# Key tiling of the forgetting-attention value product: aligned 128-key chunks with a 16-key tail, the flat value spill that feeds them, and the interleave pacing

A Trainium2 kernel in Tile, reviewed for correctness before it was run.

## The reference

~~~python
import math
import jax, jax.numpy as jnp
from jax import lax
import numpy as np
D_MODEL = 1024
BATCH = 1
SEQ = 1024
DEPTH = 1
HEAD_DIM = 64
N_META = 16
BLOCK = 128
NEG_INF = -1e30
SWA_WINDOW = 128
SWA_Q_HEADS = 8
SWA_KV_HEADS = 2
SWA_GROUP = SWA_Q_HEADS // SWA_KV_HEADS
FOX_HEADS = 8
LRU_WIDTH = D_MODEL // 2
LRU_BLOCKS = 8
LRU_BLOCK_DIM = LRU_WIDTH // LRU_BLOCKS
CONV_WIDTH = 4
LRU_C = 8.0
REL_BUCKETS = 32
REL_MAX_DIST = 128
D_FF = ((-(-8 * D_MODEL // 3)) + 255) // 256 * 256
N_BRANCH = 3
SPLIT_SIZES = (
    SWA_Q_HEADS * HEAD_DIM,
    SWA_KV_HEADS * HEAD_DIM,
    SWA_KV_HEADS * HEAD_DIM,
    FOX_HEADS * HEAD_DIM,
    FOX_HEADS * HEAD_DIM,
    FOX_HEADS * HEAD_DIM,
    FOX_HEADS,
    LRU_WIDTH,
    LRU_WIDTH,
    N_BRANCH * D_MODEL,
)
IN_COLS = sum(SPLIT_SIZES)
kernel_name = "hybrid_swa_fox_rglru_block"
def rms_norm(x, g, eps=1e-6):
    xf = x.astype(jnp.float32)
    y = xf * lax.rsqrt(jnp.mean(xf * xf, axis=-1, keepdims=True) + eps)
    return (y * g.astype(jnp.float32)).astype(x.dtype)
def pad_left(a, n):
    return jnp.pad(a, [(0, 0), (n, 0)] + [(0, 0)] * (a.ndim - 2))
def t5_bucket(dist):
    max_exact = REL_BUCKETS // 2
    d = jnp.maximum(dist, 0)
    scaled = jnp.log(jnp.maximum(d, 1).astype(jnp.float32) / max_exact) / math.log(REL_MAX_DIST / max_exact)
    large = jnp.minimum(max_exact + (scaled * (REL_BUCKETS - max_exact)).astype(jnp.int32), REL_BUCKETS - 1)
    return jnp.where(d < max_exact, d, large)
def swa_sink_attention(q, k, v, sinks, rel_table, n_pad):
    b, tp, _, dh = q.shape
    nb = tp // BLOCK
    qb = q.reshape(b, nb, BLOCK, SWA_KV_HEADS, SWA_GROUP, dh)
    def band(a):
        a = a.reshape(b, nb, BLOCK, SWA_KV_HEADS, dh)
        prev = jnp.pad(a, ((0, 0), (1, 0), (0, 0), (0, 0), (0, 0)))[:, :-1]
        return jnp.concatenate([prev, a], axis=2)
    k_band, v_band = band(k), band(v)
    s = jnp.einsum('bnqhgd,bnkhd->bnhgqk', qb, k_band).astype(jnp.float32) * (dh ** -0.5)
    q_idx = jnp.arange(BLOCK)[:, None]
    k_idx = jnp.arange(2 * BLOCK)[None, :]
    dist = q_idx + BLOCK - k_idx
    bias = rel_table.astype(jnp.float32)[t5_bucket(dist)]
    bias = bias.transpose(2, 0, 1).reshape(SWA_KV_HEADS, SWA_GROUP, BLOCK, 2 * BLOCK)
    key_abs = (jnp.arange(nb)[:, None] - 1) * BLOCK + k_idx
    mask = ((dist >= 0) & (dist < SWA_WINDOW))[None] & (key_abs >= n_pad)[:, None, :]
    s = jnp.where(mask[None, :, None, None], s + bias, NEG_INF)
    sink = sinks.astype(jnp.float32).reshape(SWA_KV_HEADS, SWA_GROUP)[None, None, :, :, None, None]
    m = jnp.maximum(jnp.max(s, axis=-1, keepdims=True), sink)
    p = jnp.exp(s - m)
    denom = jnp.sum(p, axis=-1, keepdims=True) + jnp.exp(sink - m)
    p = (p / denom).astype(v.dtype)
    o = jnp.einsum('bnhgqk,bnkhd->bnqhgd', p, v_band)
    return o.reshape(b, tp, SWA_Q_HEADS * dh)
def forgetting_attention(q, k, v, log_f, n_pad):
    b, tp, h, dh = q.shape
    nb = tp // BLOCK
    cum = jnp.cumsum(log_f, axis=1).transpose(0, 2, 1)
    k_pos = jnp.arange(tp)
    qb = q.reshape(b, nb, BLOCK, h, dh).transpose(1, 0, 2, 3, 4)
    cb = cum.reshape(b, h, nb, BLOCK).transpose(2, 0, 1, 3)
    def one_block(args):
        qi, ci, n = args
        s = jnp.einsum('bqhd,bkhd->bhqk', qi, k).astype(jnp.float32) * (dh ** -0.5)
        s = s + ci[..., :, None] - cum[:, :, None, :]
        q_pos = n * BLOCK + jnp.arange(BLOCK)
        mask = (k_pos[None, :] <= q_pos[:, None]) & (k_pos >= n_pad)[None, :]
        s = jnp.where(mask, s, NEG_INF)
        p = jax.nn.softmax(s, axis=-1).astype(v.dtype)
        return jnp.einsum('bhqk,bkhd->bqhd', p, v)
    o = lax.map(one_block, (qb, cb, jnp.arange(nb)))
    return o.transpose(1, 0, 2, 3, 4).reshape(b, tp, h * dh)
def causal_depthwise_conv(x, w, bias):
    t = x.shape[1]
    xp = jnp.pad(x, ((0, 0), (CONV_WIDTH - 1, 0), (0, 0)))
    out = xp[:, 0:t] * w[0]
    for i in range(1, CONV_WIDTH):
        out = out + xp[:, i:i + t] * w[i]
    return out + bias
def rg_lru(x, w_r, b_r, w_i, b_i, lam):
    b, t, c = x.shape
    xb = x.reshape(b, t, LRU_BLOCKS, LRU_BLOCK_DIM)
    r = jax.nn.sigmoid(jnp.einsum('bthi,hij->bthj', xb, w_r).reshape(b, t, c).astype(jnp.float32) + b_r)
    gi = jax.nn.sigmoid(jnp.einsum('bthi,hij->bthj', xb, w_i).reshape(b, t, c).astype(jnp.float32) + b_i)
    log_a = LRU_C * r * jax.nn.log_sigmoid(lam.astype(jnp.float32))
    a = jnp.exp(log_a)
    inp = jnp.sqrt(-jnp.expm1(2.0 * log_a)) * (gi * x.astype(jnp.float32))
    def combine(left, right):
        a1, b1 = left
        a2, b2 = right
        return a1 * a2, a2 * b1 + b2
    _, h = lax.associative_scan(combine, (a, inp), axis=1)
    return h.astype(x.dtype)
def setup_inputs(seed: int = 0) -> dict:
    key = jax.random.key(seed)
    ks = jax.random.split(key, 24)
    f32 = jnp.float32
    nrm = lambda k, shape, scale: jax.random.normal(k, shape, f32) * scale
    u = jax.random.uniform(ks[10], (DEPTH, LRU_WIDTH), f32, 0.9, 0.999)
    a0 = u ** (1.0 / LRU_C)
    return {
        "x": nrm(ks[0], (BATCH, SEQ, D_MODEL), 1.0),
        "meta_tokens": nrm(ks[1], (N_META, D_MODEL), 1.0),
        "rel_bias_table": nrm(ks[2], (REL_BUCKETS, SWA_Q_HEADS), 0.5),
        "norm_mix": 1.0 + nrm(ks[3], (DEPTH, D_MODEL), 0.02),
        "w_in": nrm(ks[4], (DEPTH, D_MODEL, IN_COLS), D_MODEL ** -0.5),
        "swa_sinks": nrm(ks[5], (DEPTH, SWA_Q_HEADS), 0.5),
        "fox_forget_bias": 2.0 + 3.0 * jax.random.uniform(ks[6], (DEPTH, FOX_HEADS), f32),
        "conv_w": nrm(ks[7], (DEPTH, CONV_WIDTH, LRU_WIDTH), CONV_WIDTH ** -0.5),
        "conv_b": nrm(ks[8], (DEPTH, LRU_WIDTH), 0.02),
        "lru_w_r": nrm(ks[9], (DEPTH, LRU_BLOCKS, LRU_BLOCK_DIM, LRU_BLOCK_DIM), LRU_BLOCK_DIM ** -0.5),
        "lru_b_r": nrm(ks[11], (DEPTH, LRU_WIDTH), 0.02),
        "lru_w_i": nrm(ks[12], (DEPTH, LRU_BLOCKS, LRU_BLOCK_DIM, LRU_BLOCK_DIM), LRU_BLOCK_DIM ** -0.5),
        "lru_b_i": nrm(ks[13], (DEPTH, LRU_WIDTH), 0.02),
        "lru_lambda": jnp.log(a0) - jnp.log1p(-a0),
        "w_branch": nrm(ks[14], (DEPTH, N_BRANCH, LRU_WIDTH, D_MODEL), LRU_WIDTH ** -0.5),
        "w_out": nrm(ks[15], (DEPTH, D_MODEL, D_MODEL), D_MODEL ** -0.5),
        "norm_ffn": 1.0 + nrm(ks[16], (DEPTH, D_MODEL), 0.02),
        "w_ffn_in": nrm(ks[17], (DEPTH, D_MODEL, 2 * D_FF), D_MODEL ** -0.5),
        "w_ffn_out": nrm(ks[18], (DEPTH, D_FF, D_MODEL), D_FF ** -0.5),
        "norm_final": 1.0 + nrm(ks[19], (D_MODEL,), 0.02),
    }
def reference(x, meta_tokens, rel_bias_table, norm_mix, w_in, swa_sinks, fox_forget_bias, conv_w, conv_b,
              lru_w_r, lru_b_r, lru_w_i, lru_b_i, lru_lambda, w_branch, w_out, norm_ffn, w_ffn_in,
              w_ffn_out, norm_final):
    b = x.shape[0]
    meta = jnp.broadcast_to(meta_tokens.astype(x.dtype)[None], (b, N_META, D_MODEL))
    h = jnp.concatenate([meta, x], axis=1)
    t = h.shape[1]
    n_pad = (-t) % BLOCK
    split_points = [int(p) for p in np.cumsum(SPLIT_SIZES)[:-1]]
    for l in range(DEPTH):
        u = rms_norm(h, norm_mix[l])
        proj = u @ w_in[l]
        qa, ka, va, qf, kf, vf, fl, xc, yc, gates = jnp.split(proj, split_points, axis=-1)
        o_a = swa_sink_attention(
            pad_left(qa.reshape(b, t, SWA_Q_HEADS, HEAD_DIM), n_pad),
            pad_left(ka.reshape(b, t, SWA_KV_HEADS, HEAD_DIM), n_pad),
            pad_left(va.reshape(b, t, SWA_KV_HEADS, HEAD_DIM), n_pad),
            swa_sinks[l], rel_bias_table, n_pad)[:, n_pad:]
        log_f = jax.nn.log_sigmoid(fl.astype(jnp.float32) + fox_forget_bias[l].astype(jnp.float32))
        o_f = forgetting_attention(
            pad_left(qf.reshape(b, t, FOX_HEADS, HEAD_DIM), n_pad),
            pad_left(kf.reshape(b, t, FOX_HEADS, HEAD_DIM), n_pad),
            pad_left(vf.reshape(b, t, FOX_HEADS, HEAD_DIM), n_pad),
            pad_left(log_f, n_pad), n_pad)[:, n_pad:]
        xc = causal_depthwise_conv(xc, conv_w[l], conv_b[l])
        o_c = rg_lru(xc, lru_w_r[l], lru_b_r[l], lru_w_i[l], lru_b_i[l], lru_lambda[l]) * jax.nn.gelu(yc)
        g = jax.nn.sigmoid(gates).reshape(b, t, N_BRANCH, D_MODEL)
        merged = (g[:, :, 0] * (o_a @ w_branch[l, 0])
                  + g[:, :, 1] * (o_f @ w_branch[l, 1])
                  + g[:, :, 2] * (o_c @ w_branch[l, 2]))
        h = h + merged @ w_out[l]
        u = rms_norm(h, norm_ffn[l])
        gate_ff, up_ff = jnp.split(u @ w_ffn_in[l], 2, axis=-1)
        h = h + (jax.nn.silu(gate_ff) * up_ff) @ w_ffn_out[l]
    return rms_norm(h, norm_final)[:, N_META:]
_drawn_inputs = setup_inputs
def setup_inputs(seed=0):
    import zlib
    import numpy as np
    out = dict(_drawn_inputs(seed))
    spreads = {}
    factors = {'norm_mix': 6.586,
     'swa_sinks': 8.0,
     'lru_b_r': 23.992,
     'lru_b_i': 21.561,
     'norm_ffn': 15.717,
     'norm_final': 8.028,
     'rel_bias_table': 3.207,
     'conv_b': 3.552}
    for name, (base, spread) in spreads.items():
        noise = np.random.default_rng([zlib.crc32(name.encode()), seed]).standard_normal(out[name].shape)
        drawn = base * np.exp(spread * noise) if base else spread * noise
        out[name] = __import__('jax').numpy.asarray(drawn.astype(out[name].dtype))
    for name, factor in factors.items():
        out[name] = (out[name] * factor).astype(out[name].dtype)
    return out
~~~

## The kernel before

This version passed the check below.

Parts that the change does not touch are left out, as marked.

~~~python
import math
from contextlib import ExitStack
import concourse.bass as bass
import concourse.tile as tile
from concourse import mybir
from concourse.masks import make_identity
from concourse._compat import with_exitstack
F32 = mybir.dt.float32
F32R = mybir.dt.float32r
AF = mybir.ActivationFunctionType
ALU = mybir.AluOpType
PSUM = bass.MemoryType.PSUM
DRAM = bass.MemoryType.DRAM
P = 128
D = 1024
KT = D // P
NM = 16
S = 1024
T = NM + S
NB = S // P
W0 = NM + 512
WS = 576
LINE = 512
LEAD = LINE // 4 - NM
DFF = 2816
NF = DFF // P
NEG = -1e30
EPS = 1e-6
SCALE = 0.125
QA, KA, QF, KF, XC, YC, GT = 0, 4, 5, 9, 13, 17, 21
P_CW, P_CB, P_BR, P_BI, P_LM, P_NF = 0, 16, 20, 24, 28, 32
LRU_GAP = 3500.0
GAPS = (850.0, 480.0)
CREDIT = 8
LAG = 2
FOX_PIECES = [[144], [272], [400], [272, 256], [272, 384], [400, 384], [400, 512], [272, 384, 384]]
def f32(ap):
    return ap.bitcast(F32)
@with_exitstack
def hybrid_block(ctx, tc, h_in, w_in, w_v0, w_v1, w_bd, par, rows, gains, relt, onehot,
                 maskrow, cmask, w_br, w_out, w_fi, w_fo, out):
    nc = tc.nc
    act, dve, pool, pe = nc.scalar, nc.vector, nc.gpsimd, nc.tensor
    def dma(dst, src):
        nc.sync.dma_start(f32(dst) if dst.dtype == F32R else dst, f32(src) if src.dtype == F32R else src)
    def pad(pool, n):
        pool.tile([P, n // 4], F32, name=f"pad{uid[0]}")
        uid[0] += 1
    uid = [0]
    cp = ctx.enter_context(tc.tile_pool(name="const", bufs=1, side="left"))
    wp = ctx.enter_context(tc.tile_pool(name="wstream", bufs=2, side="left"))
    zp = ctx.enter_context(tc.tile_pool(name="z", bufs=2, side="left"))
    edge = ctx.enter_context(tc.tile_pool(name="edge", bufs=1, side="right"))
# ... lines 54 to 56 left out
    up = ctxu.enter_context(tc.tile_pool(name="u", bufs=4, side="left"))
    ctx1 = ctx.enter_context(ExitStack())
    pp = ctx.enter_context(tc.tile_pool(name="psum", bufs=1, space=PSUM))
    dp = ctx.enter_context(tc.tile_pool(name="dram", bufs=1, space=DRAM))
# ... lines 61 to 63 left out
    def bank(tag, bufs, label):
        return pp.tile([P, 512], F32, tag=tag, bufs=bufs, name=nm(tag + label))
    mm_bank = lambda label="": bank("mm", 3, label)
    sc_bank = lambda label="": bank("sc", 2, label)
    tr_bank = lambda label="": bank("tr", 2, label)
    o_bank = lambda label="": bank("ob", 1, label)
    epst = cp.tile([P, 1], F32, name="epst")
    dve.memset(epst, EPS)
    warm = cp.tile([P, 1], F32, name="warm")
    act.activation(warm, epst, AF.Sqrt)
    ident = cp.tile([P, P], F32, name="ident")
    make_identity(nc, ident)
    cmt = cp.tile([P, P], F32, name="cmt")
    part = cp.tile([P, 40], F32, name="part")
    rowt = cp.tile([P, 16], F32, name="rowt")
    nsink = cp.tile([P, 8], F32, name="nsink")
    zall = cp.tile([P, 9, 8], F32, name="zall")
    lsc = cp.tile([P, 2, 4], F32, name="lsc")
    gz = dp.tile([24, P, S], F32, name="gz")
    vs = dp.tile([9, P, 10, P], F32, name="vs")
    osp = dp.tile([3, 2, 4, P, S], F32, name="osp")
    h1s = dp.tile([8, P, D], F32, name="h1s")
    cums = dp.tile([8, T], F32, name="cums")
    bts = dp.tile([8, 383], F32, name="bts")
    bss = dp.tile([P, 8, 383], F32, name="bss")
    def split(hi, lo, src, scale=None, pin=False):
        if scale is None:
            a = act.activation(hi, src, AF.Copy)
            i = dve.tensor_tensor(lo, src, f32(hi), ALU.subtract)
            if pin:
                tc.keep_in_program_order(i)
        else:
            a = act.activation(hi, src, AF.Copy, scale=scale)
            i = dve.scalar_tensor_tensor(lo, src, scale, f32(hi), ALU.mult, ALU.subtract)
        return a.ins, i.ins
    def load_w(src, n, pl=None, tag="w", bufs=None, lo_on_pool=False):
        pl = pl or wp
        kw = {} if bufs is None else dict(bufs=bufs)
        if n == D:
            raw = wp.tile([P, n], F32, tag="wr", name=nm("wr"))
        else:
            raw = pl.tile([P, n], F32, tag=tag + "r", name=nm(tag + "r"), **kw)
        dma(raw, src)
        hi = pl.tile([P, n], F32R, tag=tag + "h", name=nm(tag + "h"), **kw)
        lo = pl.tile([P, n], F32R, tag=tag + "l", name=nm(tag + "l"), **kw)
        if lo_on_pool:
            act.activation(hi, raw, AF.Copy)
            pool.tensor_tensor(lo, raw, f32(hi), ALU.subtract)
        else:
            split(hi, lo, raw)
        return hi, lo
    def mm3(ps, terms, first=True):
        n = 3 * len(terms)
        cost = ps.shape[-1] / 2.4 + 3
        i = 0
        for ah, al, bh, bl in terms:
            for a, b in ((ah, bh), (ah, bl), (al, bh)):
                pe.matmul(ps, a, b, start=first and i == 0, stop=i == n - 1, skip_group_check=not first)
                i += 1
            yield 3 * cost
# ... lines 124 to 126 left out
    def log_sigmoid(dst, z, pl, shape):
        e, s, s2, a = (pl.tile(shape, F32, name=nm("ls")) for _ in range(4))
        dve.scalar_tensor_tensor(e, z, -1.0, z, ALU.mult, ALU.min)
        act.activation(e, e, AF.Exp)
        dve.tensor_scalar(s, e, 2.0, None, ALU.add)
# ... lines 132 to 138 left out
        dve.tensor_tensor(a, a, s, ALU.mult)
        dve.tensor_scalar(s, z, 0.0, None, ALU.min)
        dve.scalar_tensor_tensor(dst, a, -2.0, s, ALU.mult, ALU.add)
    def rstd_from(q, n):
        e = cp.tile([P, 1], F32, tag="re", bufs=4, name=nm("re"))
        r = cp.tile([P, 1], F32, tag="rs", bufs=4, name=nm("rs"))
        first = q[:n, 0:1]
        if q.shape[-1] > 2:
            tc.keep_in_program_order(dve.tensor_tensor(r[:n], first, q[:n, 1:2], ALU.add))
            first = r[:n]
# ... lines 149 to 152 left out
    def rstd_of(x, n, junk):
        q = cp.tile([P, 2], F32, tag="sq2", bufs=4, name=nm("sq"))
# ... lines 155 to 159 left out
    def to_feature_major(xg, n, uh, ul, off):
        for half in range(2):
            pt = tr_bank()
            for i in range(4):
                k = 4 * half + i
                pe.transpose(pt[:, i * P:i * P + n], xg[:n, k * P:(k + 1) * P], ident[:n, :n])
            src = pt.rearrange("p (i q) -> p i q", i=4)[:, :, :n]
            ks = slice(4 * half, 4 * half + 4)
            split(uh[:, ks, off:off + n], ul[:, ks, off:off + n], src)
    def u_tile(c, a):
        if c:
            return up.tile([P, KT, 512], F32R, tag="u1", bufs=2, name=f"u{a}1")
        t = up.tile([P, LEAD + KT * WS + NM], F32R, tag="u0", bufs=2, name=f"u{a}0")
# ... lines 173 to 175 left out
    FULL = ((0, 0, 272, 0), (0, 272, 256, 272), (1, 0, 512, 528))
    REAL = ((0, NM, 512, 0), (1, 0, 512, 512))
    def proj_chunk(j, w, chunk, sink):
        c, off, n, t0 = chunk
        ps = mm_bank(f"_w{j}")
        yield from mm3(ps[:, :n], [(w[0][:, k * P:(k + 1) * P], w[1][:, k * P:(k + 1) * P],
                                    uh[c][:, k, off:off + n], ul[c][:, k, off:off + n]) for k in range(KT)])
        sink(ps, n, t0)
    def proj(j, chunks, sink, w=None):
        w = w or load_w(w_in[j], D)
# ... lines 186 to 188 left out
    def drive(main, side, gap):
        more = True
        def step():
            nonlocal more
# ... lines 193 to 198 left out
        for key in side:
            while key is not None and key not in done and more:
                credit = min(credit + step(), CREDIT * gap())
            assert key is None or key in done, key
            while more and credit < gap():
# ... lines 204 to 208 left out
    def x_sinks(pl, m):
        xr = pl.tile([P, 3 + T], F32, tag="xr", bufs=4, name=nm("xr"))
        y = pl.tile([P, S], F32, tag="y", bufs=4, name=nm("y"))
        pool.memset(xr[:, 0:3], 0.0)
        lru_in[m] = (xr, y)
        def xsink(ps, n, t0):
            act.activation(xr[:, 3 + t0:3 + t0 + n], ps[:, :n], AF.Copy)
        def ysink(ps, n, t0):
            act.activation(y[:, t0:t0 + n], ps[:, :n], AF.Copy)
        return xsink, ysink
    ra = ctx1.enter_context(tc.tile_pool(name="ra", bufs=1, side="right", reuse_waits="tile"))
    pad(ra, 128)
    with tc.tile_pool(name="r0", bufs=1, side="right", reuse_waits="tile") as r0:
        gbc = r0.tile([P, D], F32, name="gbc")
        def rows_of(t):
            return (NM, 0) if t == 0 else (P, NM + (t - 1) * P)
        def load_x(t):
            n, t0 = rows_of(t)
            xt = r0.tile([P, D], F32, tag="xt", bufs=4, name=nm("xt"))
            dma(xt[:n], h_in[t0:t0 + n])
            return xt
        def norm_in(t, xt):
            to_feature_major(*normed(t, xt))
        def normed(t, xt):
            n, t0 = rows_of(t)
            c, off = (0, t0) if t0 < W0 else (1, t0 - W0)
            xg = r0.tile([P, D], F32, tag="xg", bufs=3, name=nm("xg"))
            q = cp.tile([P, 1], F32, tag="sq", bufs=4, name=nm("sq"))
# ... lines 237 to 243 left out
        dma(gbc, gains[0:1].partition_broadcast(P))
        xts.append(load_x(2))
        n0, n1 = normed(0, xts[0]), normed(1, xts[1])
        to_feature_major(*n1)
# ... lines 248 to 251 left out
        rt = r0.tile([32, 8], F32, name="rt")
        oh = r0.tile([32, 383], F32, name="oh")
        mr = r0.tile([8, 383], F32, name="mr")
# ... lines 255 to 257 left out
        pb = sc_bank()
        pe.matmul(pb[:8, :383], rt, oh, start=True, stop=True)
        dve.tensor_tensor(mr, pb[:8, :383], mr, ALU.add)
        sinks = [x_sinks(ra, m) for m in range(2)]
        wx = [load_w(w_in[XC + m], D, r0, f"x{m}", lo_on_pool=True) for m in range(2)]
        xs34 = [load_x(t) for t in (3, 4)]
        n34 = [normed(t, xs34[t - 3]) for t in (3, 4)]
# ... lines 265 to 271 left out
        xs56 = [load_x(t) for t in (5, 6)]
        wy = [load_w(w_in[YC + m], D, lo_on_pool=True) for m in range(2)]
        for t in range(5, 7):
            norm_in(t, xs56[t - 5])
# ... lines 276 to 283 left out
        bb = r0.tile([P, 8, 383], F32, name="bb")
# ... lines 285 to 291 left out
    r1 = ctx1.enter_context(tc.tile_pool(name="r1", bufs=1, side="right", reuse_waits="tile"))
    def lru(m, bdh, bdl):
# ... lines 294 to 296 left out
        def t1(tag, dt=F32):
            return r1.tile([P, T], dt, tag=tag, bufs=1, name=nm(tag))
# ... lines 299 to 312 left out
        for dst, gi, b in ((r, 0, P_BR), (g, 1, P_BI)):
            col = slice((2 * m + gi) * P, (2 * m + gi + 1) * P)
            for t0, n in ((0, 272), (272, 256), (528, 512)):
                ps = sc_bank()
                run(mm3(ps[:, :n], [(bdh[:, col], bdl[:, col], xh[:, t0:t0 + n], xl[:, t0:t0 + n])]))
                act.activation(dst[:, t0:t0 + n], ps[:, :n], AF.Sigmoid, bias=pc(b))
                yield None
        w = t1("q")
# ... lines 321 to 329 left out
        dve.tensor_tensor_scan(hs, r, g, 0.0, ALU.mult, ALU.add)
        dve.scalar_tensor_tensor(y, hs[:, NM:T], 0.5, y, ALU.mult, ALU.mult)
        yield None
        ch, cl = t1("xh", F32R), t1("xl", F32R)
# ... lines 334 to 346 left out
    def lru_main():
# ... lines 348 to 354 left out
        lf = rv.tile([P, 9, 8], F32, name="lf")
        log_sigmoid(lf[:, 1:9], zall[:, 1:9], rv, [P, 8, 8])
        log_sigmoid(lf[:NM, 0], zall[:NM, 0], rv, [NM, 8])
        yield from proj(XC + 3, FULL, xs)
        yield from proj(YC + 3, REAL, ys)
        done.add(("lru", 3))
        cum = rv.tile([8, T], F32, name="cum")
        one = rv.tile([8, 1], F32, name="one")
        pool.memset(one, 1.0)
        for t in range(9):
            n = NM if t == 0 else P
            t0 = 0 if t == 0 else NM + (t - 1) * P
            pt = tr_bank()
            pe.transpose(pt[:8, :n], lf[:n, t], ident[:n, :n])
            dve.tensor_scalar(cum[:, t0:t0 + n], pt[:8, :n], -1.0, None, ALU.mult)
            yield 100
        dve.tensor_tensor_scan(cum, one.to_broadcast([8, T]), cum, 0.0, ALU.mult, ALU.add)
        dma(cums, cum)
        yield from values(0, w_v0, 320)
    def values(i, src, ncol):
        vh = rv.tile([P, KT, ncol], F32R, tag="vh", bufs=1, name=nm("vh"))
        vl = rv.tile([P, KT, ncol], F32R, tag="vl", bufs=1, name=nm("vl"))
        for k in range(0, KT, 2):
            raw = wp.tile([P, 2 * ncol], F32, tag="wr", name=nm("wr"))
            dma(raw, src[:, k * ncol:(k + 2) * ncol])
            split(vh[:, k:k + 2], vl[:, k:k + 2], raw.rearrange("p (k c) -> p k c", k=2))
        for t in range(9):
            n = NM if t == 0 else P
            t0 = 0 if t == 0 else NM + (t - 1) * P
            c, off = (0, t0) if t0 < W0 else (1, t0 - W0)
            ps = mm_bank(f"_v{t}")
            if t == 0:
                for k in range(KT):
                    for a, b in ((meta[:, k], vh), (meta[:, k, :NM], vl)):
                        pe.matmul(ps[:a.shape[-1], :ncol], a, b[:, k], start=k == 0 and b is vh, stop=k == KT - 1,
                                  skip_group_check=True)
                    yield 2 * (ncol / 2.4 + 3)
                low = rv.tile([NM, ncol], F32, tag="low", bufs=1, name=nm("low"))
                act.activation(low, ps[32:32 + NM, :ncol], AF.Copy)
                dve.tensor_tensor(low, ps[:NM, :ncol], low, ALU.add)
                ps = low
            else:
                yield from mm3(ps[:, :ncol], [(uh[c][:, k, off:off + P], ul[c][:, k, off:off + P],
                                               vh[:, k], vl[:, k]) for k in range(KT)])
            st = rv.tile([P, 5, 2, 64], F32R, tag="vst", bufs=2, name=nm("vst"))
            split(st[:n, :, 0], st[:n, :, 1], ps[:n, :320].rearrange("p (h d) -> p h d", h=5))
            dma(vs[t, :n, 5 * i:5 * i + 5], st[:n].rearrange("p h a d -> p h (a d)"))
            if ncol > 320:
                dve.tensor_tensor(zall[:n, t], ps[:n, 320:328], rowt[:n, 8:16], ALU.add)
    with tc.tile_pool(name="rv", bufs=1, side="right", reuse_waits="tile") as rv:
        meta = rv.tile([P, KT, 32 + NM], F32R, name="meta")
        for i, x in enumerate((uh[0], uh[0], ul[0])):
            act.activation(meta[:, :, i * NM:i * NM + NM], x[:, :, :NM], AF.Copy)
        drive(lru_main(), lru_side(), lambda: LRU_GAP)
    ctx1.close()
    with ExitStack() as ctx2:
        r2 = ctx2.enter_context(tc.tile_pool(name="r2", bufs=1, side="right", reuse_waits="tile"))
        rq = ctx2.enter_context(tc.tile_pool(name="rq", bufs=1, side="right", reuse_waits="tile"))
        rk = ctx2.enter_context(tc.tile_pool(name="rk", bufs=1, side="right", reuse_waits="tile"))
        def at(shape, dt, tag, bufs):
            return (rk if tag == "k" else rq if tag == "q" else r2).tile(shape, dt, tag=tag, bufs=bufs, name=nm(tag))
        def q_proj(j, st):
            st += [at([P, S], F32R, "q", 3) for _ in range(2)]
            def sink(ps, n, t0):
                sl = slice(t0, t0 + n)
                for h in range(2):
                    a, b = slice(64 * h, 64 * h + 64), slice(64 - 64 * h, 128 - 64 * h)
                    act.activation(st[h][a, sl], ps[a, :n], AF.Copy, scale=SCALE)
                    dve.scalar_tensor_tensor(st[h][b, sl], ps[a, :n], SCALE, f32(st[h][a, sl]),
                                             ALU.mult, ALU.subtract)
            yield from proj(j, REAL, sink)
        def k_proj(j, st):
            st += [[at([P, T], F32R, "k", 6) for _ in range(2)] for _ in range(2)]
            def sink(ps, n, t0):
                sl = slice(t0, t0 + n)
                for h in range(2):
                    a = slice(64 * h, 64 * h + 64)
                    split(st[h][0][a, sl], st[h][1][a, sl], ps[a, :n])
            yield from proj(j, FULL, sink)
            for h in range(2):
                a, b = slice(64 * h, 64 * h + 64), slice(64 - 64 * h, 128 - 64 * h)
                for x in st[h]:
                    dma(x[b], x[a])
        def load_v(h):
            v = at([P, 9, P], F32R, "v", 2)
            if h == 0:
                pad(r2, 320 + 5632)
            pool.memset(f32(v[:, 0]), 0.0)
            dma(v[:, 1:], vs[1:, :, h].rearrange("t p c -> p t c"))
            dma(v[:NM, 0], vs[0, :NM, h])
            return v
        def out_sum(ob, ot, h, q0, n):
            a, b = slice(64 * h, 64 * h + 64), slice(64 - 64 * h, 128 - 64 * h)
            o = ot[a, q0:q0 + n]
            act.activation(o, ob[b, :n], AF.Copy)
            dve.tensor_tensor(o, ob[a, :n], o, ALU.add)
        def spill_o(g, m, ot):
            for c in range(2):
                sl = slice(512 * c, 512 * c + 512)
                oh_, ol_ = at([P, 512], F32R, "ph", 3), at([P, 512], F32R, "pl", 3)
                split(oh_, ol_, ot[:, sl])
                dma(osp[g, 0, m, :, sl], oh_)
                dma(osp[g, 1, m, :, sl], ol_)
        def pv_pieces(pieces, vt, ob):
            n_mm = 2 * sum(len(g) for g in pieces)
            count = 0
            pend = []
            def pv(todo, ph, pl):
                nonlocal count
                for c, a, b, q0 in todo:
                    for x in (ph, pl):
                        pe.matmul(ob[:, q0:q0 + b - a], vt[:, c], x[:, a:b],
                                  start=count == 0, stop=count == n_mm - 1, skip_group_check=True)
                        count += 1
            for grp in pieces:
                tb = tr_bank()
                ph, pl = at([P, 512], F32R, "ph", 3), at([P, 512], F32R, "pl", 3)
                todo, col = [], 0
                for c, cols, q0 in grp:
                    w0 = col
                    for src in cols:
                        pe.transpose(tb[:, col:col + P], src, ident)
                        col += P
                    todo.append((c, w0, col, q0))
                split(ph[:, :col], pl[:, :col], tb[:, :col])
                pend.append((todo, ph, pl))
                yield None
                if len(pend) > LAG:
                    pv(*pend.pop(0))
                    yield None
            while pend:
                pv(*pend.pop(0))
                yield None
        def swa_scores(m, h, g4, qst, kst, bt, out):
            head = 2 * m + h
            kh, kl = kst[head // 4]
            sm = at([P, 3, 4], F32, "sm", 4)
            s4 = at([P, 4, 256], F32, "s", 5)
            out.append(s4)
            for jj in range(4):
                j = 4 * g4 + jj
                lo = 112 if j == 0 else 0
                k0 = P * (j - 1) + NM + lo
                nk = 256 - lo
                sc = sc_bank()
                qs = qst[h][:, P * j:P * j + P]
                pe.matmul(sc[:, :nk], qs, kh[:, k0:k0 + nk], start=True, stop=False)
                pe.matmul(sc[:, :nk], qs, kl[:, k0:k0 + nk], start=False, stop=True)
                dve.tensor_tensor_reduce(s4[:, jj, lo:], sc[:, :nk], bt[:, lo:], -1.0,
                                         nsink[:, head:head + 1], ALU.add, ALU.min, sm[:, 0, jj:jj + 1])
                act.activation(s4[:, jj, lo:], s4[:, jj, lo:], AF.Exp, bias=sm[:, 0, jj:jj + 1],
                               scale=-1.0, accum_out=sm[:, 1, jj:jj + 1])
# ... lines 507 to 510 left out
            for jj in range(4):
                lo = 112 if g4 == 0 and jj == 0 else 0
                (dve if jj % 2 else pool).tensor_scalar(s4[:, jj, lo:], s4[:, jj, lo:], sm[:, 1, jj:jj + 1],
                                                        1.0, ALU.mult, ALU.mult)
        def swa_values(m, h, g4, s4, vt, ot):
            ob = o_bank()
            pieces = []
            for grp in ((0, 1), (2, 3), (4,)):
                p = []
                for cc in grp:
                    c = 4 * g4 + cc
                    cols = []
                    if cc > 0:
                        cols.append(s4[:, cc - 1, P:256])
                    if cc < 4:
                        k0 = 112 if c == 0 else 0
                        cols.append(s4[:, cc, k0:k0 + P])
                    p.append((c, cols, P * max(cc - 1, 0)))
                pieces.append(p)
            yield from pv_pieces(pieces, vt, ob)
            out_sum(ob, ot, h, 512 * g4, 512)
        def fox_scores(h, t, qst, kst, nb, nbd, out):
            kh, kl = kst[h]
            sm = at([P, 2, 8], F32, "sm", 4)
            for i in range(2):
                j = 2 * t + i
                nk = NM + P * (j + 1)
                s = at([P, T], F32, "s", 5)
                out.append(s)
                pi = 0
                qs = qst[h][:, P * j:P * j + P]
                k0 = 0
                mx = 3e38
                for n in FOX_PIECES[j]:
                    sc = sc_bank()
                    pe.matmul(sc[:, :n], qs, kh[:, k0:k0 + n], start=True, stop=False)
                    pe.matmul(sc[:, :n], qs, kl[:, k0:k0 + n], start=False, stop=True)
                    parts = [(0, n, nb[:, k0:k0 + n])]
                    if k0 + n == nk:
                        parts = [(0, n - P, nb[:, k0:k0 + n - P]), (n - P, n, nbd[:, j * P:j * P + P])]
                    for a, b, bias in parts:
                        acc = sm[:, i, pi:pi + 1]
                        dve.tensor_tensor_reduce(s[:, k0 + a:k0 + b], sc[:, a:b], bias, -1.0,
                                                 mx, ALU.add, ALU.min, acc)
                        mx = acc
                        pi += 1
                    k0 += n
                    yield None
                den = sm[:, i, 7:8]
                act.activation(s[:, :nk], s[:, :nk], AF.Exp, bias=mx, scale=-1.0, accum_out=den)
                dve.reciprocal(den, den)
                pool.tensor_scalar(s[:, :nk], s[:, :nk], den, 1.0, ALU.mult, ALU.mult)
        def fox_values(h, t, st, vt, ot):
            ob = o_bank()
            last = 2 * t + 2
            def piece(c):
                k0 = 0 if c == 0 else NM + P * (c - 1)
                if c == last:
                    return c, [st[1][:, k0:k0 + P]], P
                return c, [st[i][:, k0:k0 + P] for i in range(2)], 0
            pieces = [[piece(0), piece(last)]]
            pieces += [[piece(x) for x in range(c, min(c + 2, last))] for c in range(1, last, 2)]
            yield from pv_pieces(pieces, vt, ob)
            out_sum(ob, ot, h, 256 * t, 256)
        def interleave(a, b):
            yield next(a)
            live = [a, iter(b)]
            while live:
                for g in list(live):
                    try:
                        yield next(g)
                    except StopIteration:
                        live.remove(g)
        stacks = {}
        def side():
            prev = iter(())
            for g in range(2):
                mixer[0] = g
                for m in range(4):
# ... lines 590 to 593 left out
                    for h in range(2):
                        head = 2 * m + h
                        if g == 0:
                            if head % 4 == 0:
                                vt = load_v(head // 4)
                            bt = at([P, T], F32, "nb", 2)[:, :256]
                            flat = bss.rearrange("q h i -> q (h i)")
                            dma(bt, bass.AP(flat.tensor, flat.offset + head * 383 + 127,
                                            [[8 * 383 - 1, P], [1, 256]]))
                        else:
                            vt = load_v(2 + head)
                            nb = at([P, T], F32, "nb", 2)
                            dma(nb, cums[head:head + 1].partition_broadcast(P))
                            nbd = at([P, NB, P], F32, "nbd", 2)
                            pool.tensor_tensor(
                                nbd, nb[:, NM:].rearrange("p (j k) -> p j k", j=NB),
                                cmt.rearrange("p (j k) -> p j k", j=1).to_broadcast([P, NB, P]), ALU.add)
                            nbd = nbd.rearrange("p j k -> p (j k)")
                        for u in range(4 if g else 2):
                            st = []
                            if g == 0:
                                sc = swa_scores(m, h, u, qst, kst, bt, st)
                            else:
                                sc = fox_scores(h, u, qst, kst, nb, nbd, st)
                            yield from interleave(sc, prev)
                            prev = fox_values(h, u, st, vt, ot) if g else swa_values(m, h, u, st[0], vt, ot)
                            if u == (3 if g else 1) and h == 1:
                                prev = then(prev, spill_o, g, m, ot)
# ... lines 622 to 634 left out
        def gate(j):
            def zsink(ps, n, t0):
                zt = zp.tile([P, 512], F32, tag="z", bufs=2, name=nm("z"))
                act.activation(zt, ps[:, :n], AF.Copy)
                dma(gz[j, :, t0:t0 + n], zt)
            yield from proj(GT + j, REAL, zsink)
        def main():
            yield from gate(gates.pop(0))
            while crit or gates:
                if crit and (crit[0][2] is None or crit[0][2] in ready or not gates):
                    key, j, _ = crit.pop(0)
                    st = stacks[key] = []
                    yield from (q_proj if key[0] == "q" else k_proj)(j, st)
                    done.add(key)
                else:
                    yield from gate(gates.pop(0))
        drive(main(), side(), lambda: GAPS[mixer[0]])
    ctxu.close()
    ctx4 = ctx.enter_context(ExitStack())
    mp = ctx4.enter_context(tc.tile_pool(name="m4", bufs=16, side="left", reuse_waits="tile"))
    bp = ctx4.enter_context(tc.tile_pool(name="b4", bufs=8, side="right", reuse_waits="tile"))
    def hl_tile(pl):
        t = pl.tile([P, D], F32R, tag="m4", name=nm("hl"))
        return t[:, :512], t[:, 512:]
    def pair_tile(pl, **kw):
        return [pl.tile([P, D], F32R, tag="m4", name=nm("pt"), **kw).rearrange("p (k t) -> p k t", k=2)
                for a in range(2)]
    def o_tiles(pl):
        return [[pl.tile([P, S], F32R, tag="m4", name=nm("o4")) for k in range(4)]
# ... lines 664 to 667 left out
    def fetch(g, m, tp):
        raw = (zp if g == 1 else tp).tile([P, 512], F32, tag="z", bufs=2, name=nm("wb"))
        dma(raw, w_br[g, m])
        sgs = [tp.tile([P, 512], F32, tag="sg", bufs=4, name=nm("sg")) for c in range(2)]
# ... lines 672 to 674 left out
    def branch(g, m, o, fetched, sink):
        raw, sgs = fetched
        wh, wl = (wp.tile([P, 512], F32R, tag=x, name=nm(x)) for x in ("wh", "wl"))
# ... lines 678 to 687 left out
    with tc.tile_pool(name="r3", bufs=16, side="right", reuse_waits="tile") as r3:
        oA, oC, oF = o_tiles(r3), o_tiles(r3), o_tiles(bp)
        for g, o in ((0, oA), (2, oC)):
            for k in range(4):
                load_o(o, g, k)
        todo = [(g, m) for m in range(8) for g in (0, 2)]
        def step(g, m, o, sink):
            i = 2 * m + g // 2
            f = ahead.pop(0)
            if i + 2 < len(todo):
                ahead.append(fetch(*todo[i + 2], r3))
            branch(g, m, o, f, sink)
        ahead = [fetch(*x, r3) for x in todo[:2]]
        for m in range(8):
            if m >= 4:
                load_o(oF, 1, m - 4)
            acc = mp.tile([P, S], F32, tag="m4", name=nm("macc"))
            macc.append(acc)
            step(0, m, oA, lambda c, sl, ps, sg: dve.tensor_tensor(acc[:, sl], ps, sg, ALU.mult))
            def sink(c, sl, ps, sg):
                dve.tensor_tensor(sg, ps, sg, ALU.mult)
                pool.tensor_tensor(acc[:, sl], sg, acc[:, sl], ALU.add)
            step(2, m, oC, sink)
    mt = [[None] * KT for _ in range(2)]
    u2 = [[], []]
    with tc.tile_pool(name="r4", bufs=1, side="right", reuse_waits="tile") as r4:
        woh = r4.tile([P, KT, D], F32R, name="woh")
        wol = r4.tile([P, KT, D], F32R, name="wol")
        with tc.tile_pool(name="r4a", bufs=1, side="right", reuse_waits="tile") as r4a:
            def fetch_f(m):
                raw = wp.tile([P, D], F32, tag="wr", name=nm("wor"))
# ... lines 719 to 723 left out
            for m in range(8):
# ... lines 725 to 727 left out
                def sink(c, sl, ps, sg):
                    dve.tensor_tensor(sg, ps, sg, ALU.mult)
                    pool.tensor_tensor(sg, sg, macc[m][:, sl], ALU.add)
                    mt[c][m] = hl_tile(mp)
                    late.append((*mt[c][m], sg))
                    if len(late) > 1:
                        split(*late.pop(0), pin=True)
                branch(1, m, oF, f, sink)
                split(woh[:, m], wol[:, m], raw)
            split(*late.pop(0))
        with tc.tile_pool(name="r4b", bufs=1, side="right", reuse_waits="tile") as r4b:
            for c in range(2):
                u2[c] = [pair_tile(mp if c else bp) for k in range(KT // 2)]
                for tt in range(4 * c, 4 * c + 4):
                    ht = r4.tile([P, D], F32, tag="ht", bufs=2, name=nm("ht"))
                    dma(ht, h_in[NM + tt * P:NM + (tt + 1) * P])
                    t0 = (tt - 4 * c) * P
                    q = slice(t0, t0 + P)
                    for half in range(2):
                        n = slice(512 * half, 512 * half + 512)
# ... lines 748 to 752 left out
                    xg = r4b.tile([P, D], F32, tag="xg", bufs=1, name=nm("xg"))
                    r = rstd_of(halves(ht), P, halves(xg))
                    dve.tensor_scalar(xg, ht, r, None, ALU.mult)
                    for half in range(2):
                        pt = tr_bank()
                        for i in range(4):
                            k = 4 * half + i
                            pe.transpose(pt[:, i * P:(i + 1) * P], xg[:, k * P:(k + 1) * P], ident)
                        for i in range(4):
                            k = 4 * half + i
                            split(*(x[:, k % 2, q] for x in u2[c][k // 2]), pt[:, i * P:(i + 1) * P],
                                  part[:, P_NF + k:P_NF + k + 1])
    NJ = NF // 2
    asp = [dp.tile([NJ, P, 512], F32, name=f"asp{i}") for i in range(7)]
    bsp = {i: dp.tile([NJ, P, 512], F32, name=f"bsp{i}") for i in (2, 3, 4, 6)}
# ... lines 768 to 771 left out
    with tc.tile_pool(name="r5", bufs=1, side="right", reuse_waits="tile") as r5:
        def t5(tag, bufs, n=512):
            return r5.tile([P, n], F32, tag=tag, bufs=bufs, name=nm(tag))
        def product(ps, a, b, first=True):
            run(mm3(ps, [(a[:, 0, k * P:(k + 1) * P], a[:, 1, k * P:(k + 1) * P],
                          b[k // 2][0][:, k % 2], b[k // 2][1][:, k % 2]) for k in range(4)], first))
        def operand(pl, tag, bufs, src):
            t = pl.tile([P, 2, 512], F32R, tag=tag, bufs=bufs, name=nm(tag))
# ... lines 780 to 795 left out
        def fetch_fi(f, i):
            w = []
            for s in range(2):
                pl = wp if i % 2 else r5
                raw = pl.tile([P, D], F32, tag="wr", bufs=2, name=nm("wr"))
# ... lines 801 to 886 left out
        def combine_w(j):
# ... lines 888 to 893 left out
            t2 = zp.tile([P, 512], F32, tag="z", bufs=2, name=nm("t2"))
# ... lines 895 to 900 left out
        def combine_a(j, a11, a21, a12, a22):
            s2 = zp.tile([P, 512], F32, tag="z", bufs=2, name=nm("t2"))
# ... lines 903 to 950 left out
    with (tc.tile_pool(name="ring0", bufs=4, side="right", reuse_waits="tile") as r7,
          tc.tile_pool(name="ring1", bufs=10, side="right", reuse_waits="tile") as r8,
          tc.tile_pool(name="r6", bufs=1, side="right", reuse_waits="tile") as r6):
        def h_tile(tt, half):
            t = r6.tile([P, 512], F32, name=f"h{tt}{half}")
# ... lines 956 to 963 left out
        def operands(i, j):
            raw = wp.tile([P, 2, 512], F32, tag=("wr", "wh", "wl")[j % 3], bufs=2, name=nm("raw"))
# ... lines 966 to 969 left out
            t = pl.tile([P, 2, 2, 512], F32R, tag="ab", name=nm("ab"))
            split(t[:, 0], t[:, 1], raw)
            return t[:, 0], t[:, 1]
        def product2(i, banks, first=True, by_token=None):
            def mm(x, ops, js):
                q = slice(x * P, (x + 1) * P)
# ... lines 976 to 995 left out
        sums = cp.tile([P, 8, 2], F32, name="sums")
        def total(tt, half):
            o = ho[tt][half]
            junk = r6.tile([P, 512], F32, tag="jk", bufs=2, name=nm("jk"))
# ... lines 1000 to 1008 left out
        gfc = r6.tile([P, D], F32, name="gfc")
# ... lines 1010 to 1028 left out
        for x in range(4):
            add(dve, ho[x][1], xb[x], ho[x][1])
            total(x, 1)
            finish(x)
        def last(x):
            add(dve, ho[4 + x][0], yb[x], ho[4 + x][0])
            total(4 + x, 0)
# ... lines 1036 to 1048 left out
def kernel(**inputs):
# ... lines 1050 to 1090 left out
    for name, x in arrays.items():
        feed[f"{name}_dram"] = np.ascontiguousarray(x)
        args[name] = nc.dram_tensor(f"{name}_dram", x.shape, F32, kind="ExternalInput").ap()
    out = nc.dram_tensor("out_dram", (S, D), F32, kind="ExternalOutput").ap()
# ... lines 1095 to 1099 left out
~~~

## The change

The forgetting-attention value product used to treat the 16 meta keys as a chunk of their own, padded to 128 with zero value rows. The new version cuts the keys into 128-wide chunks from key 0, so each 128-query block ends in a 16-key tail that only its last 16 queries can see. That tail is transposed by a small matmul against the last 16 identity columns and contracted over 16 partitions. The value spill becomes a flat array of 1040 token rows, so both chunkings can be loaded from it, and the pacing constant rises because each head now has fewer steps.

~~~diff
--- before.py
+++ after.py
@@ -29,9 +29,9 @@
 SCALE = 0.125
 QA, KA, QF, KF, XC, YC, GT = 0, 4, 5, 9, 13, 17, 21
 P_CW, P_CB, P_BR, P_BI, P_LM, P_NF = 0, 16, 20, 24, 28, 32
 LRU_GAP = 3500.0
-GAPS = (850.0, 480.0)
+GAPS = (850.0, 590.0)
 CREDIT = 8
 LAG = 2
 FOX_PIECES = [[144], [272], [400], [272, 256], [272, 384], [400, 384], [400, 512], [272, 384, 384]]
 def f32(ap):
@@ -79,9 +79,9 @@
     nsink = cp.tile([P, 8], F32, name="nsink")
     zall = cp.tile([P, 9, 8], F32, name="zall")
     lsc = cp.tile([P, 2, 4], F32, name="lsc")
     gz = dp.tile([24, P, S], F32, name="gz")
-    vs = dp.tile([9, P, 10, P], F32, name="vs")
+    vs = dp.tile([T, 10, P], F32, name="vs")
     osp = dp.tile([3, 2, 4, P, S], F32, name="osp")
     h1s = dp.tile([8, P, D], F32, name="h1s")
     cums = dp.tile([8, T], F32, name="cums")
     bts = dp.tile([8, 383], F32, name="bts")
@@ -397,9 +397,9 @@
                 yield from mm3(ps[:, :ncol], [(uh[c][:, k, off:off + P], ul[c][:, k, off:off + P],
                                                vh[:, k], vl[:, k]) for k in range(KT)])
             st = rv.tile([P, 5, 2, 64], F32R, tag="vst", bufs=2, name=nm("vst"))
             split(st[:n, :, 0], st[:n, :, 1], ps[:n, :320].rearrange("p (h d) -> p h d", h=5))
-            dma(vs[t, :n, 5 * i:5 * i + 5], st[:n].rearrange("p h a d -> p h (a d)"))
+            dma(vs[t0:t0 + n, 5 * i:5 * i + 5], st[:n].rearrange("p h a d -> p h (a d)"))
             if ncol > 320:
                 dve.tensor_tensor(zall[:n, t], ps[:n, 320:328], rowt[:n, 8:16], ALU.add)
     with tc.tile_pool(name="rv", bufs=1, side="right", reuse_waits="tile") as rv:
         meta = rv.tile([P, KT, 32 + NM], F32R, name="meta")
@@ -438,11 +438,15 @@
         def load_v(h):
             v = at([P, 9, P], F32R, "v", 2)
             if h == 0:
                 pad(r2, 320 + 5632)
-            pool.memset(f32(v[:, 0]), 0.0)
-            dma(v[:, 1:], vs[1:, :, h].rearrange("t p c -> p t c"))
-            dma(v[:NM, 0], vs[0, :NM, h])
+            if h < 2:
+                pool.memset(f32(v[:, 0]), 0.0)
+                dma(v[:, 1:], vs[NM:, h].rearrange("(t p) c -> p t c", p=P))
+                dma(v[:NM, 0], vs[:NM, h])
+            else:
+                dma(v[:, :8], vs[:S, h].rearrange("(t p) c -> p t c", p=P))
+                dma(v[:NM, 8], vs[S:, h])
             return v
         def out_sum(ob, ot, h, q0, n):
             a, b = slice(64 * h, 64 * h + 64), slice(64 - 64 * h, 128 - 64 * h)
             o = ot[a, q0:q0 + n]
@@ -460,11 +464,11 @@
             count = 0
             pend = []
             def pv(todo, ph, pl):
                 nonlocal count
-                for c, a, b, q0 in todo:
+                for c, a, b, q0, nk in todo:
                     for x in (ph, pl):
-                        pe.matmul(ob[:, q0:q0 + b - a], vt[:, c], x[:, a:b],
+                        pe.matmul(ob[:, q0:q0 + b - a], vt[:nk, c], x[:nk, a:b],
                                   start=count == 0, stop=count == n_mm - 1, skip_group_check=True)
                         count += 1
             for grp in pieces:
                 tb = tr_bank()
@@ -472,11 +476,15 @@
                 todo, col = [], 0
                 for c, cols, q0 in grp:
                     w0 = col
                     for src in cols:
-                        pe.transpose(tb[:, col:col + P], src, ident)
-                        col += P
-                    todo.append((c, w0, col, q0))
+                        nk = src.shape[-1]
+                        if nk == P:
+                            pe.transpose(tb[:, col:col + P], src, ident)
+                        else:
+                            pe.matmul(tb[:nk, col:col + nk], src, ident[:, P - nk:], start=True, stop=True)
+                        col += nk
+                    todo.append((c, w0, col, q0, nk))
                 split(ph[:, :col], pl[:, :col], tb[:, :col])
                 pend.append((todo, ph, pl))
                 yield None
                 if len(pend) > LAG:
@@ -561,16 +569,14 @@
                 dve.reciprocal(den, den)
                 pool.tensor_scalar(s[:, :nk], s[:, :nk], den, 1.0, ALU.mult, ALU.mult)
         def fox_values(h, t, st, vt, ot):
             ob = o_bank()
-            last = 2 * t + 2
+            last = 2 * t + 1
             def piece(c):
-                k0 = 0 if c == 0 else NM + P * (c - 1)
-                if c == last:
-                    return c, [st[1][:, k0:k0 + P]], P
-                return c, [st[i][:, k0:k0 + P] for i in range(2)], 0
-            pieces = [[piece(0), piece(last)]]
-            pieces += [[piece(x) for x in range(c, min(c + 2, last))] for c in range(1, last, 2)]
+                return c, [st[i][:, P * c:P * c + P] for i in range(c == last, 2)], P * (c == last)
+            pieces = [[piece(c), piece(c + 1)] for c in range(0, last - 1, 2)]
+            pieces += [[piece(last - 1), piece(last)]]
+            pieces[-1] += [(last + i, [st[i][:, P * (last + i):P * (last + i) + NM]], P * (i + 1) - NM) for i in range(2)]
             yield from pv_pieces(pieces, vt, ob)
             out_sum(ob, ot, h, 256 * t, 256)
         def interleave(a, b):
             yield next(a)
~~~

## The check

The check is the build for the chip, then a run in the instruction-level simulator with its race detector on. The run must end, and the outputs must be finite and agree with the reference within bounds. The ways it can end:

A. it passes
B. a data race: two accesses to the same memory (SBUF, PSUM or DRAM) that nothing orders, a PSUM bank conflict among them
C. a semaphore race: a wait that different increments can meet, or an increment or clear that is not ordered with a wait and can change what the wait sees
D. deadlock or hang: instructions wait on each other for ever, whether the build finds the cycle, the simulator stops, or the run times out
E. NaN or inf turns up in an output or on the way
F. wrong values: finite, but they differ from the reference by more than the check allows
G. a read of memory that was never written or still holds another tile's data, or an access out of bounds
H. the build refuses the kernel: no space, an operand or instruction that the hardware rules do not allow, or a check of the builder such as low-precision accumulation
I. the chip stops the program with an error

## The review, before the run

**Value spill (DRAM).** `vs` is now `[T, 10, P]`. `values` writes rows `t0:t0 + n`: 0–15, then eight blocks of 128 up to 1040, so every row is written for both head groups. For `h < 2`, `vs[NM:, h]` gives 1024 rows as 8×128 into `v[:, 1:]`, the same contents as before. For `h >= 2`, `vs[:S, h]` fills `v[:, :8]` and `vs[S:, h]` puts 16 rows into `v[:NM, 8]`. These are tile accesses, so Tile orders them. Safe.

**Unwritten part of `v`.** `v[16:, 8]` is no longer written for the fox heads. Chunk 8 is used only at t = 3 as the tail `last + 1`, with `vt[:nk, c]` and nk = 16. It is never read beyond the written rows. Safe.

**Chunk arithmetic.** Query block j has 128(j+1)+16 valid score columns.
- With j = 2t + i, full chunks run to 2t for i = 0 and to 2t+1 = `last` for i = 1.
- `range(c == last, 2)` and `P * (c == last)` select this correctly.
- The tails start at 128(2t+1) and 128(2t+2) and end exactly at each `nk`.
- Query r of a block is token 16+128j+r and sees tail keys only for r ≥ 112, so destinations 112 and 240 with 16 columns are right. The omitted probabilities are masked to zero.

**Small transpose.** `pe.matmul(tb[:nk, col:col + nk], src, ident[:, P - nk:], ...)` computes src.T times the last 16 identity columns. That is 16 keys by queries 112–127, the layout wanted.

**Accumulation in `ob`.** The first matmul is chunk 0 over columns 0–255 with `start`. Every later write lands on set bits. `n_mm` counts the tail pieces too. Safe.

**SWA path.** Every source is 128 wide, so `nk == P` and behaviour is unchanged.

**Pacing.** Per fox head the value groups fall from 2+3+4+5 = 14 to 1+2+3+4 = 10. With two yields per group and 14 score yields, the total goes from 42 to 34. 42·480 = 20160 against 34·590 = 20060, so projections advance at nearly the old rate per head. No new slot pressure on `q` or `k`.

**PSUM bank `tb`, the place that deserves the least trust.** The last group of every `fox_values` holds 256 + 128 + 16 + 16 = 416 columns, which fits the bank. Columns 0–383 are written on all 128 partitions by transposes. Columns 384–415 are written by the two small matmuls on `tb[:nk]` only, which is partitions 0–15.

The evacuation is still `split(ph[:, :col], pl[:, :col], tb[:, :col])`. ScalarE reads `tb[:, :416]` on all partitions, and VectorE reads it again. Partitions 16–127 of those 32 columns were never written in this tile.

The `start` flag does not help. The Trainium skill's PSUM page says it clears written bits over the bank and the quadrants touched, and leaves the data as it was. Partitions 32–127 are not even in the quadrant touched.

The `tr` tag has two slots, already used by `to_feature_major` and by earlier groups that fill 512 columns. The bytes therefore still belong to an earlier tile. The garbage would never reach the output, because `pv` takes `x[:nk, a:b]`. But the simulator refuses the read itself.

It first happens at the first fox head, t = 0, where the only group already has the tails. Nothing clears the tail columns, and no separate `[:nk]` split exists for them. The rest of the kernel avoids such reads: `to_feature_major` reads only `[:, :, :n]`, and the SWA code starts at `lo`.

**Other risks.** Races are unlikely, since Tile orders the tile accesses. A builder objection to 16-row float32r operands or to a DRAM tile with 1040 leading rows is possible but small.

A 14%, B 1%, C 1%, D 2%, E 4%, F 2%, G 71%, H 4%, I 1%.

Forecast: G

## The result

The version read memory that it had not written, or went out of bounds.

~~~text
RuntimeError: Attempt to read data for psum tensor tr_673_4202 (id: 261) accessed memory that's potentially conflicting with
  - tr_657_4138 (line 65, id: 256)
~~~

## The repair

A later version passed the same check. Against the failing version:

~~~diff
--- before.py
+++ after.py
@@ -467,30 +467,33 @@
                 nonlocal count
                 for c, a, b, q0, nk in todo:
                     for x in (ph, pl):
                         pe.matmul(ob[:, q0:q0 + b - a], vt[:nk, c], x[:nk, a:b],
                                   start=count == 0, stop=count == n_mm - 1, skip_group_check=True)
                         count += 1
             for grp in pieces:
                 tb = tr_bank()
                 ph, pl = at([P, 512], F32R, "ph", 3), at([P, 512], F32R, "pl", 3)
-                todo, col = [], 0
+                todo, col, full = [], 0, 0
                 for c, cols, q0 in grp:
                     w0 = col
                     for src in cols:
                         nk = src.shape[-1]
                         if nk == P:
                             pe.transpose(tb[:, col:col + P], src, ident)
+                            full = col + P
                         else:
                             pe.matmul(tb[:nk, col:col + nk], src, ident[:, P - nk:], start=True, stop=True)
                         col += nk
                     todo.append((c, w0, col, q0, nk))
-                split(ph[:, :col], pl[:, :col], tb[:, :col])
+                split(ph[:, :full], pl[:, :full], tb[:, :full])
+                if col > full:
+                    split(ph[:NM, full:col], pl[:NM, full:col], tb[:NM, full:col])
                 pend.append((todo, ph, pl))
                 yield None
                 if len(pend) > LAG:
                     pv(*pend.pop(0))
                     yield None
             while pend:
                 pv(*pend.pop(0))
                 yield None
         def swa_scores(m, h, g4, qst, kst, bt, out):
~~~

## Which parts matter

Each of these was run through the same check:

- only the part of the repair at lines 476 to 476 (from `todo, col = [], 0`) of the failing version: read memory that it had not written, or went out of bounds, as before
- only the part of the repair at lines 483 to 483 (from `else:`) of the failing version: read memory that it had not written, or went out of bounds, as before
- the repair without its part at lines 476 to 476 (from `todo, col = [], 0`) of the failing version: passed the check
- the repair without its part at lines 483 to 483 (from `else:`) of the failing version: was refused by the build ("AssertionError: Activation input 0 (tr_285_2160) has a count below 1 in its access pattern [[512, 128], [1, 0]] ([step, count] per dimension): it is an empty slice. Skip the instruction when the slice is empty (on trn2 a count of 0 can hang the engine's next instruction) /   line 589, in interleave: yield next(g) /   line 540, in swa_values: yield from pv_pieces(pieces, vt, ob)")
- the repair without its part at lines 487 to 487 (from `split(ph[:, :col], pl[:, :col], tb[:, :col])`) of the failing version: read memory that it had not written, or went out of bounds, as before

## Why

The fault is in `pv_pieces`. It arises between the new write `pe.matmul(tb[:nk, col:col + nk], src, ident[:, P - nk:], start=True, stop=True)` and the unchanged read `split(ph[:, :col], pl[:, :col], tb[:, :col])`.

Before the change every source was 128 columns wide. Each transpose therefore wrote 128 partitions by 128 columns, and `tb[:, :col]` held only bytes that the current tile had written.

The change gives `fox_values` two tail pieces of 16 columns in the last group of each call. At t = 0 `last` is 1, and that group is the only one. `piece(0)` brings two full sources (256 columns), `piece(1)` brings one (128), and the tails bring 16 + 16, so `col` ends at 416.

Columns 0–383 are written on all partitions. Columns 384–415 are written on partitions 0–15 only, because the output is `tb[:nk, ...]` with nk = 16. `split` then reads all 416 columns on all 128 partitions. Partitions 16–127 of the last 32 columns still belong to whichever tile held that bank before.

The `tr` tag has two slots and has long been in use, so there is such a tile. The message says this: a read of PSUM tensor `tr_673_4202` meets memory of `tr_657_4138`, allocated on line 65, the `pp.tile` call in `bank`.

Within `split` the ScalarE copy reads `tb` first in dependency order, since the VectorE subtract also needs `hi`. The message does not name the instruction.

The repair reads each region only as far as it was written:

- Line 487 becomes a split of `[:, :full]`, followed by a split of `[:NM, full:col]` when there are tails. This removes the stale read. The repair without this part failed as before.
- The line `full = col + P`, added before `else:`, supplies the boundary. Without it `full` stays 0 and the build refuses the empty slice, reached through `swa_values`. On its own it does nothing.
- The initial `full = 0` is not needed, and the repair without it passed. Every group starts with a 128-wide source, so `full` is set afresh before it is used. It is only good hygiene.

The two necessary parts are therefore the new splits and the assignment of `full`.

This is a cure of the read, not a masking of it: the unwritten bytes are no longer read, nor copied into `ph` and `pl`. The numbers were not at stake, because `pv` takes `vt[:nk, c]` and `x[:nk, a:b]` and drops partitions 16–127 of the tail. The spill layout, `load_v`, the chunk indices and `GAPS` are untouched by the repair, and the repaired version passed with them.

The evidence does not settle which head or trip raised the error. By the code, the first fox call already contains the bad read. Nor does it show what `tr_657_4138` had written in those bytes. Clearing the tail columns before the matmul should also satisfy the checker (not run).

## On a chip

Probably only the checker objects. The chip would copy old PSUM contents into rows 16–127 of the tail columns of `ph` and `pl`, and `pv` never reads those rows; this rests on the code, and on the skill's PSUM page for a bank keeping its old data where a matmul does not write. No chip run is shown.

## The review in hindsight

The review was right in both cause and letter. The deciding step compared the written region with the read region of one bank: "Columns 384–415 are written by the two small matmuls on `tb[:nk]` only", against "ScalarE reads `tb[:, :416]` on all partitions".

It then closed the two ways out. `start` clears bits rather than data, and the two `tr` slots had earlier owners, so the read would meet another tile's bytes. It also saw that `pv` discards the garbage, which kept it from forecasting wrong values or NaN.

Its claim that the error comes at the first fox head, t = 0, follows from the code, but the message neither confirms nor contradicts it.

The places it passed as safe (the flat spill, the chunk arithmetic, the SWA path, the pacing) all stand in the repaired version that passed; the SWA path there reads the same columns through `full`.

## What to carry to other kernels

When a change lets some pieces of a shared tile be narrower in partitions than the rest, find every instruction that reads the whole tile and compare its partitions and columns with what was written in that trip. A consumer that later slices the garbage away does not make the intermediate copy legal in the simulator. When splitting such a copy into a full part and a tail, make sure that neither slice can be empty: the run without the assignment of `full` was refused by the build for exactly that.
